# A change to a kernel

A Trainium2 kernel in Tile. Each change is traced through the code before it is run; then its result is given, and at the end why.

## The inputs

From the reference program:

~~~python
D_MODEL = 1024
BATCH = 1
SEQ = 512
DEPTH = 1
CHUNK = 64
CONV_CH = D_MODEL
CONV_WIDTH = 31
SG_WIDTH = D_MODEL
SG_HEADS = 8
SG_HEAD_DIM = SG_WIDTH // SG_HEADS
SG_BLOCK = 128
N_GROUPS = 4
EXPERTS_PER_GROUP = 8
N_EXPERTS = N_GROUPS * EXPERTS_PER_GROUP
TOP_K = 2
D_EXPERT = D_MODEL // 2
EXPERT_BLOCK = 256
IN_COLS = 2 * CONV_CH + 2 * SG_WIDTH + 2 * D_MODEL
EPS = 1e-6
DEPTH_2 = 2
N_META = 16
MIX_WIDTH = D_MODEL
ATTN_WIDTH = MIX_WIDTH // 2
CONV_WIDTH_2 = MIX_WIDTH - ATTN_WIDTH
HEAD_DIM = 64
N_Q_HEADS = ATTN_WIDTH // HEAD_DIM
N_KV_HEADS = 2
GROUP = N_Q_HEADS // N_KV_HEADS
KV_WIDTH = N_KV_HEADS * HEAD_DIM
CONV_GROUPS = 8
CONV_K = 3
WINDOW = 128
BLOCK = 128
LEAD_PAD = BLOCK - N_META
ROPE_THETA = 500000.0
ROT_DIM = HEAD_DIM // 4
D_FF = 4 * D_MODEL
IN_WIDTH = ATTN_WIDTH + 2 * KV_WIDTH + 3 * CONV_WIDTH_2
_drawn_inputs = setup_inputs
def setup_inputs(seed=0):
    out = dict(first_inputs(seed))
    for name, value in second_inputs(seed + 1).items():
        if name != "x":
            out[name + "_2"] = value
    return out
def setup_inputs(seed=0):
    import zlib
    import numpy as np
    out = dict(_drawn_inputs(seed))
    spreads = {}
    factors = {'sg_ln_g': 8.712,
     'b_sg': 18.482,
     'b_router_group': 50.854,
     'b_router_expert': 31.675,
     'sinks_2': 8.0,
     'conv_b': 3.312,
     'conv_ln_g': 5.864,
     'conv_ln_b': 6.898,
     'b_conv_out': 2.813,
     'sg_ln_b': 23.046,
     'b_sg_out': 3.339,
     'b_out': 3.79,
     'norm_ffn_g': 5.009}
    for name, (base, spread) in spreads.items():
        noise = np.random.default_rng([zlib.crc32(name.encode()), seed]).standard_normal(out[name].shape)
        drawn = base * np.exp(spread * noise) if base else spread * noise
        out[name] = __import__('jax').numpy.asarray(drawn.astype(out[name].dtype))
    for name, factor in factors.items():
        out[name] = (out[name] * factor).astype(out[name].dtype)
    return out
~~~

## The kernel

This version passes the check below. Parts that the changes do not touch are left out, as marked.

~~~python
from collections import deque
from contextlib import ExitStack
import numpy as np
import concourse.bacc as _bacc
import concourse.bass as bass
import concourse.tile as tile
from concourse import mybir
from concourse.bass import ds
from concourse.bass_utils import run_bass_kernel_spmd
F32 = mybir.dt.float32
F32R = mybir.dt.float32r
BF16 = mybir.dt.bfloat16
I32 = mybir.dt.int32
AF = mybir.ActivationFunctionType
ALU = mybir.AluOpType
AX = mybir.AxisListType
PSUM = bass.MemoryType.PSUM
D = 1024
KC = 8
T = 512
NT = 4
EPS = 1e-6
TAPS = 31
UNIT = 1024
NE = 32
NSTAT = 2
NHEAVY = 6
# ... lines 28 to 34 stand in the diff
        self.at, n = {}, 0
        for name, w in spec:
            self.at[name] = (n, w)
            n += w
        self.n = n
C1 = Cols([
    ("g_mix", 8), ("b_a1", 8), ("b_a2", 8), ("b_u", 8), ("b_ga", 8), ("b_gb", 8),
    ("conv_b", 8), ("cln_g", 8), ("cln_b", 8), ("b_co", 8), ("b_so", 8), ("b_out", 8),
    ("g_ffn", 8), ("g_fin", 8), ("g_sg", 8), ("conv_w", 8 * TAPS),
])
CS = Cols([
    ("ident", 128), ("tri", 128), ("ii", 64), ("eye32", 32), ("iota64", 64), ("iota128", 128), ("iota32", 32),
    ("g4", 4), ("e8", 8), ("sort", 32), ("cap", 32), ("off", 1), ("pid", 1), ("p64", 1),
])
C2 = Cols([("pre", 8), ("post", 8), ("mpre", 8), ("mpost", 8), ("ag", 4), ("cg", 4), ("cw", 12)])
class Stream:
    def __init__(self, nc, raw, parts, ahead):
        self.nc, self.raw, self.parts, self.ahead = nc, raw, parts, ahead
        self.todo, self.ready, self.split = deque(), deque(), 0
        self.late, self.lag = deque(), False
    def plan(self, *sources):
        self.todo.extend((s, True) for s in sources)
    def plan_raw(self, *sources):
        self.todo.extend((s, False) for s in sources)
    def _emit(self):
        nc = self.nc
        src, cut = self.todo.popleft()
        src = src() if callable(src) else src
        w = self.raw.tile([128, UNIT], F32, tag="raw", name="raw")
        nc.sync.dma_start(w, src)
        if not cut:
            self.ready.append((w, None))
            return
        hi = self.parts.tile([128, UNIT], F32R, tag="whi", name="whi")
        lo = self.parts.tile([128, UNIT], F32R, tag="wlo", name="wlo")
        nc.scalar.activation(hi, w, AF.Copy)
        self.late.append((lo, w, hi))
        if not self.lag:
            self.lower()
        self.ready.append((hi, lo))
        self.split += 1
    def lower(self):
        while self.late:
            lo, w, hi = self.late.popleft()
            self.nc.vector.tensor_tensor(lo, w, hi.bitcast(F32), op=ALU.subtract)
    def begin(self, n, parts):
        src, m = [self.todo.popleft()[0] for _ in range(n)], UNIT // parts
        w = [self.raw.tile([128, UNIT], F32, tag="raw", name="raw") for _ in range(n)]
        for _ in range(n):
            self.ready.append((self.parts.tile([128, UNIT], F32R, tag="whi", name="whi"),
                               self.parts.tile([128, UNIT], F32R, tag="wlo", name="wlo")))
            self.split += 1
        pieces = [(i, slice(j * m, j * m + m)) for j in range(parts) for i in range(n)]
        self.cuts = deque((w[i], self.ready[i], s) for i, s in pieces)
        return [lambda i=i, s=s: self.nc.sync.dma_start(w[i][:, s], src[i][:, s]) for i, s in pieces]
    def cut(self, n):
        for _ in range(n):
            w, (hi, lo), s = self.cuts.popleft()
            self.nc.scalar.activation(hi[:, s], w[:, s], AF.Copy)
            self.nc.vector.tensor_tensor(lo[:, s], w[:, s], hi[:, s].bitcast(F32), op=ALU.subtract)
    def get(self, ahead=None):
        self.prefetch(1 + (self.ahead if ahead is None else ahead))
        u = self.ready.popleft()
        if u[1] is not None:
            self.split -= 1
        return u
    def prefetch(self, n):
        while self.todo and (not self.ready or self.split < n and len(self.ready) - self.split < 6):
            self._emit()
class Kernel:
    def __init__(self, tc, a, dbg=None):
        self.tc, self.nc, self.a, self.dbg = tc, tc.nc, a, dbg or {}
        self.bg = deque()
    def run_bg(self, n):
        while n > 0 and self.bg:
            n -= self.bg.popleft()()
    def split(self, hi, lo, src):
        self.nc.scalar.activation(hi, src, AF.Copy)
        self.nc.vector.tensor_tensor(lo, src, hi.bitcast(F32), op=ALU.subtract)
    def mm3(self, out, whi, wlo, xhi, xlo, first, last):
# ... lines 115 to 177 left out
    def chunk(self, name, dt=F32):
        return self.ck.tile([128, T], dt, tag="ck", bufs=39, name=name)
    def bank(self, name, shape=(128, T)):
        return self.ps.tile(list(shape), F32, tag="bank", bufs=8, name=name)
    def block1(self, x1):
        nc, tc, a, ws = self.nc, self.tc, self.a, self.ws
        chunk, bank, col = self.chunk, self.bank, self.col
# ... lines 185 to 209 left out
        held = []
# ... lines 211 to 234 left out
        with ExitStack() as es:
            rp = es.enter_context(tc.tile_pool(name="rp1", bufs=1, side="right", reuse_waits="tile"))
            def tmp(name, dt=F32):
                return rp.tile([128, T], dt, tag="tmp", bufs=5, name=name)
            def small(name):
                return rp.tile([128, NT], F32, tag="small", bufs=4, name=name)
            act(rp.tile([128, 1], F32, name="soon"), self.eps, AF.Sqrt)
# ... lines 242 to 244 left out
            loads = [lambda c=c: nc.sync.dma_start(x1[c], a["xT"][c]) for c in range(KC)]
# ... lines 246 to 250 left out
            for c in range(KC):
                if c in (0, 4):
                    ws.cut(1)
                hi, lo = chunk("gh", F32R), chunk("gl", F32R)
                act(hi, x1[c], AF.Copy, scale=col("g_mix", c))
# ... lines 256 to 258 left out
                act(sq[c], x1[c], AF.Square)
                stt(lo, x1[c], col("g_mix", c), hi.bitcast(F32), op0=ALU.mult, op1=ALU.subtract)
# ... lines 261 to 266 left out
            rsb = chunk("rsb")
# ... lines 268 to 273 left out
            def rms_rows(diag):
# ... lines 275 to 277 left out
                act(rp.tile([128, 1], F32, name="early"), self.eps, AF.Sigmoid)
                bg.extend((1.3, lambda c=c: normed(c)) for c in range(KC))
                bg.append(first.pop())
            def normed(c):
                n, hl = tmp("xn"), (chunk("xnh", F32R), chunk("xnl", F32R))
                stt(n, x1[c], col("g_mix", c), rsb, op0=ALU.mult, op1=ALU.mult)
# ... lines 284 to 288 left out
            wst = rp.tile([128, 8, 128], F32, name="wst")
            rows = {}
            ones_r = rp.tile([2, 128], F32R, name="ones_r")
            act(ones_r, self.ones[:2], AF.Copy)
            ypad = TAPS - 1
            A, y = [None] * KC, x1
            def padded(name):
                return rp.tile([128, T + ypad], F32, tag="A", bufs=KC, name=name)
            def tap(c, i):
                s = A[c][:, i:i + T]
# ... lines 299 to 348 left out
            def cn_out(c):
                tt(y[c], y[c], state["r"], op=ALU.mult)
                act(y[c], y[c], AF.Silu, bias=col("cln_b", c), scale=col("cln_g", c))
                yn.append((chunk("yh", F32R), chunk("yl", F32R)))
# ... lines 353 to 371 left out
            for c in range(KC):
# ... lines 373 to 401 left out
                if c == 4:
                    for h in range(2):
                        def row(i, n=1):
                            return bass.AP(tensor=a["rows"].tensor, offset=a["rows"].offset + i * D + h * T, ap=[[0, n], [1, T]])
                        rows["v", h] = chunk("bv")[:2], chunk("bvh", F32R)[:2], chunk("bvl", F32R)[:2]
                        nc.gpsimd.dma_start(rows["v", h][0], row(0, 2))
                        for i in (1, 2):
                            rows[i, h] = chunk("sgr")[:2]
# ... lines 410 to 417 left out
            st = rp.tile([128, NT, 2, 6], F32, name="st")
            for h in range(2):
# ... lines 420 to 435 left out
                for t in range(NT):
                    v[t][h] = chunk("v")
# ... lines 438 to 441 left out
            mv = rp.tile([128, NT, 2], F32, name="mv")
# ... lines 443 to 457 left out
            sgb = [chunk("sgb") for _ in range(2)]
# ... lines 459 to 465 left out
            for c in range(KC):
                p = bank("p")
                products([p], xn)
                uc = chunk("u")
# ... lines 470 to 484 left out
            def head(h):
# ... lines 486 to 494 left out
                s[h] = chunk("sh", F32R), chunk("sl", F32R)
                lag(*s[h], sv)
            mixb = []
            def gate_b(c):
                p = bank("p")
                products([p], xn)
                mixb.append(chunk("gb") if c < 6 else padded("gb")[:, :T])
# ... lines 502 to 519 left out
            for c in range(KC):
                p = bank("p")
                products([p], xn)
                ga.append(chunk("ga"))
# ... lines 524 to 528 left out
            def conv_out(c, p):
                stt(ga[c], p, col("b_co", c), ga[c], op0=ALU.add, op1=ALU.mult)
                tt(mixb[c], mixb[c], ga[c], op=ALU.add)
                mix.append((chunk("mh", F32R), chunk("ml", F32R)))
# ... lines 533 to 541 left out
    def mixed(self, x1, mix, rp, rt):
        nc = self.nc
        wr = rp.tile([128, KC, 4 + NE], F32, name="wr")
        nc.sync.dma_start(wr, self.a["wr"])
        x = []
        for c in range(KC):
            x.append(self.chunk("x0"))
            nc.sync.dma_start(x[c], self.a["xT"][c])
        acc, hg = self.chunk("acc"), [None] * KC
        tok = rt.tile([128, NT, D], F32, name="tok")
        pl = [self.bank("pl") for _ in range(NT)]
        def tokens(c):
# ... lines 554 to 556 left out
            p = self.bank("pt")
# ... lines 558 to 565 left out
        for c in range(KC):
# ... lines 567 to 571 left out
            nc.vector.scalar_tensor_tensor(x1[c], p, self.col("b_out", c), x[c], op0=ALU.add, op1=ALU.add)
            hg[c] = self.chunk("hg")
            nc.vector.tensor_scalar(hg[c], x1[c], self.col("g_ffn", c), None, op0=ALU.mult)
            if c == 0:
                nc.scalar.activation(acc, x1[c], AF.Square)
            else:
                sq = self.chunk("sq")
                nc.scalar.activation(sq, x1[c], AF.Square)
                nc.vector.tensor_tensor(acc, acc, sq, op=ALU.add)
                tokens(c - 1)
            if c == KC - 2:
                nc.scalar.activation(rp.tile([128, 1], F32, name="warm"), self.eps, AF.Sqrt)
# ... lines 584 to 590 left out
    def router(self, acc, tok, pl, rp):
        nc, a = self.nc, self.a
        V, tt = nc.vector, nc.vector.tensor_tensor
        def new(name, *shape, dt=F32, pool=None):
            return (pool or rp).tile([128] + list(shape), dt, name=name)
        def keep(name, *shape, dt=F32):
            return new(name, *shape, dt=dt, pool=self.cp)
        def first(name, vals, m, iota, n):
            e = new(name + "_e", NT, n)
            tt(e, vals, m[:, :, None].to_broadcast([128, NT, n]), op=ALU.is_equal)
            io = iota[:, None, :].to_broadcast([128, NT, n])
            tt(e, e, io, op=ALU.mult)
# ... lines 603 to 605 left out
            tt(o, io, i[:, :, None].to_broadcast([128, NT, n]), op=ALU.is_equal)
# ... lines 607 to 616 left out
        for h in range(2):
            for t in range(NT):
                hh[t][h] = self.chunk("hh", F32R)
                nc.scalar.activation(hh[t][h], tok[:, t, h * 512:h * 512 + 512], AF.Copy, scale=r[:, t:t + 1])
        self.hh, self.hl = hh, hl
        def lower(h):
            for t in range(NT):
                hl[t][h] = self.chunk("hl", F32R)
# ... lines 625 to 642 left out
        A = []
# ... lines 644 to 647 left out
        A = [t.rearrange("p t g e -> p t (g e)") for t in A]
# ... lines 649 to 670 left out
        gt = [self.chunk("gt") for _ in range(2)]
# ... lines 672 to 706 left out
        def rows():
# ... lines 708 to 710 left out
            rwT = self.chunk("rwT")
# ... lines 712 to 722 left out
        def keys():
# ... lines 724 to 733 left out
            for i in range(2):
                kd.append(self.chunk("kd"))
                self.diag(kd[i], self.key[i], self.TT)
        def keys_rows(i):
            pb, kb = self.bank("pb"), self.chunk("keyb")
# ... lines 739 to 811 left out
    def setup(self, g):
        blocks, table = self.groups[g], self.rwp if g else self.rw
        nb = len(blocks)
        P = []
        for i in range(2):
            pt = self.chunk("P", F32R)[:, :2 * nb * 128].rearrange("p (t n) -> p t n", t=2)
            for b, ps in enumerate(blocks):
                n = len(ps)
                m = 128 // n
                io = self.cst("iota128", m)
                self.nc.vector.tensor_tensor(
                    pt[:, :, b * 128:b * 128 + 128].rearrange("p t (q j) -> p t q j", q=n),
                    io[:, None, None, :].to_broadcast([128, 2, n, m]),
                    table[:, 2 * i:2 * i + 2, ps[0]:ps[0] + n, None].to_broadcast([128, 2, n, m]), op=ALU.is_equal)
            P += [pt[:, 0], pt[:, 1]]
        self.xg[g] = [[self.chunk("xg", F32R) for _ in range(4)] for _ in blocks]
        self.onehot[g] = P
    def gather(self, g, *cs):
        blocks, P = self.groups[g], self.onehot[g]
        n = 128 * len(blocks)
        pg = [self.bank("pg") for _ in cs]
        for s, src in enumerate((self.hh, self.hl)):
            for p, c in zip(pg, cs):
                for t in range(NT):
                    self.nc.tensor.matmul(p[:, s * n:s * n + n], src[t][c // 4][:, (c % 4) * 128:(c % 4) * 128 + 128],
                                          P[t], start=t == 0, stop=t == NT - 1)
        for p, c in zip(pg, cs):
            for b, ps in enumerate(blocks):
                q = len(ps)
                dst = self.xg[g][b][c // 2].rearrange("p (c q s j) -> p c q s j", c=2, q=q, s=2)[:, c % 2]
                view = p[:, :2 * n].rearrange("p (s b q j) -> p b q s j", s=2, b=len(blocks), q=q)[:, b]
                self.nc.scalar.activation(dst, view, AF.Copy)
    def experts(self, x1, rp, rest):
        nc, ws = self.nc, self.ws
        V, mm = nc.vector, nc.tensor.matmul
        groups, xg, onehot = self.groups, self.xg, self.onehot
        wsl, hs, made = {}, {}, {}
        def setup_weights(g):
            table = self.rwp if g else self.rw
            pw = self.bank("pw")
            for b, ps in enumerate(groups[g]):
                m = 128 // len(ps)
                for q, p in enumerate(ps):
                    for t in range(NT):
                        mm(pw[q * m:q * m + m, b:b + 1], onehot[g][t][:, b * 128 + q * m:b * 128 + q * m + m].bitcast(F32),
                           table[:, t, NE + p:NE + p + 1], start=t == 0, stop=t == NT - 1)
            wsl[g] = rp.tile([128, 2], F32, tag="wsl", bufs=4, name="wsl")
            V.tensor_copy(wsl[g][:, :len(groups[g])], pw[:, :len(groups[g])])
        def gu(g, b, q, fill):
            pg, pu = self.bank("gate"), self.bank("up")
            light = len(groups[g][b]) == 2
            for j in range(8):
                hi, lo = ws.get()
                po = (pg, pu)[j % 2]
                for kk in range(2):
                    c = 2 * (j // 2) + kk
                    xt, s = xg[g][b][c // 2], slice(kk * 512, kk * 512 + 512)
                    if light:
                        xh = xt[:, kk * 256 + q * 128:kk * 256 + q * 128 + 128]
                    else:
                        xh, xl = xt[:, kk * 256:kk * 256 + 128], xt[:, kk * 256 + 128:kk * 256 + 256]
                    mm(po, xh, hi[:, s], start=c == 0, stop=False)
                    mm(po, xh, lo[:, s], start=False, stop=c == KC - 1 and light)
                    if not light:
                        mm(po, xl, hi[:, s], start=False, stop=c == KC - 1)
                fill(j)
            gs, us = self.chunk("gs"), self.chunk("us")
            nc.scalar.activation(gs, pg, AF.Copy)
            V.tensor_copy(us, pu)
            return gs, us
        def hidden(g, b, q, gs, us):
            light = len(groups[g][b]) == 2
            m, eye = (64, self.cst("ii")) if light else (128, self.ident)
            if light:
                t = self.bank("gT")
                pt = [t[:, :256], t[:, 256:]]
            else:
                pt = [self.bank("gT"), self.bank("uT")]
            for src, dst in zip((gs, us), pt):
                for f in range(4):
                    mm(dst[:, f * m:(f + 1) * m], src[:, f * 128:(f + 1) * 128], eye, start=True, stop=True)
            h = hs[g, b, q] = self.chunk("hs")[:, :4 * m]
            nc.scalar.activation(h, pt[0], AF.Silu)
            V.tensor_tensor(h, h, pt[1], op=ALU.mult)
        def to_tokens(g, b):
            ps = groups[g][b]
            base = rp.tile([128, 1], F32, tag="base", bufs=2, name="base")
            V.tensor_scalar(base, self.cst("pid" if len(ps) == 1 else "p64"), float(ps[0] * KEY), None, op0=ALU.add)
            pt = self.chunk("PT", F32R)
            V.tensor_scalar(pt, self.keyb[0], base, None, op0=ALU.is_equal)
            V.scalar_tensor_tensor(pt, self.keyb[1], base, pt.bitcast(F32), op0=ALU.is_equal, op1=ALU.add)
            return pt
        def down(g, b, final):
            n = len(groups[g][b])
            m = 128 // n
            pt = to_tokens(g, b)
            py = [self.bank("y0"), self.bank("y1")]
            for k in range(4):
                w = [ws.get(0 if final else None)[0] for _ in range(n)]
                if final and k == 3:
                    ws.prefetch(LATE)
                for h in range(2):
                    for q in range(n):
                        i = (h + q) % 2
                        mm(py[i][q * m:q * m + m], hs[g, b, q][:, k * m:k * m + m], w[q][:, i * 512:i * 512 + 512],
                           start=k == 0, stop=k == 3)
                slot(n)
            ys, wc = [], wsl[g][:, b:b + 1]
            for h in range(2):
                yh = rp.tile([128, T], F32R, tag="y", bufs=12, name="yh")
                yl = rp.tile([128, T], F32R, tag="y", bufs=12, name="yl")
                nc.scalar.activation(yh, py[h], AF.Copy, scale=wc)
                V.scalar_tensor_tensor(yl, py[h], wc, yh.bitcast(F32), op0=ALU.mult, op1=ALU.subtract)
                ys.append((yh, yl))
            return ys, pt
        def combine(batch, c):
            pc = self.bank("pc")
            last = len(batch) - 1
            for n, (ys, pt) in enumerate(batch):
                yh, yl = ys[c // 4]
                s = slice((c % 4) * 128, (c % 4) * 128 + 128)
                mm(pc, yh[:, s], pt, start=n == 0, stop=False)
                mm(pc, yl[:, s], pt, start=False, stop=n == last)
            V.tensor_tensor(x1[c], x1[c], pc, op=ALU.add)
        class Spread:
            def __init__(self):
                self.pieces, self.left, self.credit = deque(), 1, 0.0
            def put(self, pieces, slots, wait):
                self.pieces.extend(pieces)
                self.left, self.credit, self.wait = slots, 0.0, wait
            def slot(self, n=1):
                if self.pieces:
                    self.left -= n
                    self.wait -= n
                    if self.wait < 0:
                        self.credit += n * len(self.pieces) / max(self.left + n, 1)
                        self.run(int(self.credit + 1e-6))
            def run(self, n):
                for _ in range(min(n, len(self.pieces))):
                    self.credit -= 1
                    self.pieces.popleft()()
        gathers, combines = Spread(), Spread()
        def slot(n=1):
            gathers.slot(n)
            combines.slot(n)
        def later(batch):
            if batch:
                combines.run(99)
                combines.put([lambda c=c: combine(batch, c) for c in range(KC)], 32, 4)
        rest = deque(rest)
        batch, prev = [], None
        steps = self.steps(groups)
        n_gu = 0
        for i, (kind, g, b, q) in enumerate(steps):
            if kind == "down":
                final = i == len(steps) - 1
                if final:
                    later(batch)
                    batch = []
                    combines.run(len(combines.pieces) - 5)
# ... lines 972 to 983 stand in the diff
                if g + 1 < len(groups):
                    self.setup(g + 1)
                    ahead = sum(8 for s in steps[i:] if s[0] == "gu" and s[1] == g)
                    ahead += sum(4 * len(groups[s[1]][s[2]]) for s in steps[i:] if s[0] == "down" and s[1] < g)
                    ahead += sum(4 * len(ps) for ps in groups[g][:-1])
                    gathers.put([lambda g=g, c=c: self.gather(g + 1, c) for c in range(KC)]
                                + [lambda g=g: setup_weights(g + 1)], ahead - 1, 1)
                if n_gu == 1:
                    rest.appendleft(lambda: setup_weights(0))
            def fill(j):
                if j == 1 and prev:
                    hidden(*prev)
                if rest and (n_gu or j in (3, 5, 7)) and j > 1:
                    rest.popleft()()
                slot()
            prev = (g, b, q) + gu(g, b, q, fill)
            n_gu += 1
    def overflow(self, x1, rp):
        nc, tc = self.nc, self.tc
        V, mm = nc.vector, nc.tensor.matmul
        tt, ts, stt = V.tensor_tensor, V.tensor_scalar, V.scalar_tensor_tensor
        ctr = rp.tile([128, 1], F32, name="ctr")
        V.memset(ctr, 0.0)
        n = nc.values_load(self.ntot[0:1, 0:1], min_val=0, max_val=NE + 16)
        with tc.For_i(0, n, 1):
            def new(name, *shape, dt=F32):
                return rp.tile([128] + list(shape), dt, name=name)
            d, m, kk = new("od", NE), new("om", NE), new("ok", NE)
            ts(d, self.oov, ctr, -1.0, op0=ALU.subtract, op1=ALU.mult)
            tt(m, self.nov, d, op=ALU.is_gt)
            stt(m, d, 0.0, m, op0=ALU.is_ge, op1=ALU.mult)
            stt(kk, self.cst("iota32"), float(KEY), self.cst("cap"), op0=ALU.mult, op1=ALU.add)
            stt(kk, d, 128.0, kk, op0=ALU.mult, op1=ALU.add)
            key, ef, ei = new("okey", 1), new("oef", 1), new("oei", 1, dt=I32)
            stt(kk, kk, 1.0, m, op0=ALU.mult, op1=ALU.mult, accum_out=key)
            stt(m, m, 1.0, self.eo, op0=ALU.mult, op1=ALU.mult, accum_out=ef)
            V.tensor_copy(ei, ef)
            ts(ctr, ctr, 1.0, None, op0=ALU.add)
            e = nc.sync.value_load(ei[0:1, 0:1], min_val=0, max_val=NE - 1)
            io = rp.tile([128,128], F32, tag="y", bufs=12, name="oio")
            ts(io, self.cst("iota128"), key, None, op0=ALU.add)
            P, Pw, Pt = self.chunk("oP"), self.chunk("oPw"), self.chunk("oPt")
            for t in range(NT):
                s = slice(t * 128, t * 128 + 128)
                k0, k1 = (self.key[i][:, t:t + 1] for i in range(2))
                w0, w1 = (self.wts[i][:, t:t + 1] for i in range(2))
                ts(P[:, s], io, k0, None, op0=ALU.is_equal)
                stt(P[:, s], io, k1, P[:, s], op0=ALU.is_equal, op1=ALU.add)
                ts(Pw[:, s], io, k0, w0, op0=ALU.is_equal, op1=ALU.mult)
                ts(Pt[:, s], io, k1, w1, op0=ALU.is_equal, op1=ALU.mult)
            tt(Pw, Pw, Pt, op=ALU.add)
            pw = self.bank("pw")
            for t in range(NT):
                mm(pw[:, 0:1], Pw[:, t * 128:t * 128 + 128], self.ones[:, 0:1], start=t == 0, stop=t == NT - 1)
            wc = new("owc", 1)
            V.tensor_copy(wc, pw[:, 0:1])
            xs = []
            for q in range(2):
                p = self.bank("pg")
                for j in range(4):
                    o = p[:, j * 128:j * 128 + 128]
                    for t in range(NT):
                        for i, src in enumerate((self.hh, self.hl)):
                            mm(o, src[t][q][:, j * 128:j * 128 + 128].bitcast(F32), P[:, t * 128:t * 128 + 128],
                               start=t + i == 0, stop=t + i == NT)
                xs.append(self.chunk("ox"))
                V.tensor_copy(xs[q], p)
            pgu = [self.bank("gate"), self.bank("up")]
            def weights(j, h):
                w = self.chunk("ow")
                nc.sync.dma_start(w, self.a["we"][ds(e, 1), j].rearrange("o p n -> (o p) n")[:, h * 512:h * 512 + 512])
                return w
            for j in range(8):
                for h in range(2):
                    c = 2 * (j // 2) + h
                    mm(pgu[j % 2], xs[c // 4][:, (c % 4) * 128:(c % 4) * 128 + 128], weights(j, h),
                       start=c == 0, stop=c == KC - 1)
            gus, pT = [], []
            for i in range(2):
                gus.append(self.chunk("ogu"))
                V.tensor_copy(gus[i], pgu[i])
                pT.append(self.bank("oT"))
                for f in range(4):
                    mm(pT[i][:, f * 128:f * 128 + 128], gus[i][:, f * 128:f * 128 + 128], self.ident, start=True, stop=True)
            hid = self.chunk("oh")
            nc.scalar.activation(hid, pT[0], AF.Silu)
            tt(hid, hid, pT[1], op=ALU.mult)
            py = [self.bank("y0"), self.bank("y1")]
            for k in range(4):
                for h in range(2):
                    mm(py[h], hid[:, k * 128:k * 128 + 128], weights(8 + k, h), start=k == 0, stop=k == 3)
            base = new("obase", 1)
            ts(base, self.cst("pid"), key, None, op0=ALU.add)
            PT = self.chunk("oPT")
            ts(PT, self.keyb[0], base, None, op0=ALU.is_equal)
            stt(PT, self.keyb[1], base, PT, op0=ALU.is_equal, op1=ALU.add)
            ys = [self.chunk("oy") for _ in range(2)]
            for h in range(2):
                ts(ys[h], py[h], wc, None, op0=ALU.mult)
            for c in range(KC):
                pc = self.bank("pc")
                mm(pc, ys[c // 4][:, (c % 4) * 128:(c % 4) * 128 + 128], PT, start=True, stop=True)
                tt(x1[c], x1[c], pc, op=ALU.add)
    NM = 16
    N2 = 528
    MID = 272
    T2 = ([(0, 16), (16, 128), (144, 128)], [(272, 128), (400, 128)])
    def chunk2(self, name, dt=F32):
        return self.c2.tile([128, self.N2], dt, tag="c2", bufs=42, name=name)
    def pair(self, name):
        return self.p2.tile([128, 2, 512], F32, tag="mm", bufs=3, name=name)
    def b2(self, name):
        return self.p2.tile([128, 512], F32, tag="b", bufs=2, name=name)
    def half(self, meta, hf):
        return slice(self.MID, self.N2) if hf else slice(0 if meta else self.NM, self.MID)
    def tiles2(self, meta, hf):
        return self.T2[hf][(0 if meta or hf else 1):]
    def cols2(self, meta):
        return slice(0 if meta else self.NM, self.N2)
    def whole(self, ps, meta):
        if meta:
            n = self.N2 // 2
            return ps[:, :, :n], lambda t: t.rearrange("p (a n) -> p a n", a=2)
# ... lines 1107 to 1181 left out
    class Chain:
        def __init__(self, k, mean, meta, cols=None):
            self.k, self.mean, self.meta, self.cols = k, mean, meta, cols
            self.acc = [k.c2.tile([128, k.MID], F32, tag="acc", bufs=4, name="acc") for _ in range(2)]
# ... lines 1186 to 1191 left out
        def add(self, hf, src):
# ... lines 1193 to 1198 left out
            sq = k.c2.tile([128, k.MID], F32, tag="sq", bufs=2, name="sq")
# ... lines 1200 to 1202 left out
        def stats(self, hf):
# ... lines 1204 to 1206 left out
            pr, r = k.b2("pr"), k.c2.tile([128, 4], F32, tag="r", bufs=6, name="r")
# ... lines 1208 to 1221 left out
        def diag(self, hf, r, tiles):
            k, nc = self.k, self.k.nc
            self.d[hf] = d = k.c2.tile([128, k.MID], F32, tag="d", bufs=2, name="d")
# ... lines 1225 to 1238 left out
        def squares(k, r, meta):
            out, o = [], 0 if meta else 1
            for n in (3 - o, 2):
                t = k.c2.tile([128, 4], F32, tag="pw", bufs=4, name="pw")
# ... lines 1243 to 1246 left out
        def powers(self):
            k, nc = self.k, self.k.nc
            out = []
            for hf in range(2):
# ... lines 1251 to 1253 left out
                t = [k.c2.tile([128, 4], F32, tag="pw", bufs=4, name="pw") for _ in range(2)]
# ... lines 1255 to 1272 left out
    def block2(self, h, out):
# ... lines 1274 to 1294 left out
        of, op = C1.at["g_fin"][0], C2.at["pre"][0]
# ... lines 1296 to 1361 left out
        for l in range(2):
# ... lines 1363 to 1404 left out
            vtok, vmeta = self.chunk2("vtok"), self.c2.tile([128, 128], F32, tag="vm", bufs=1, name="vm")
# ... lines 1406 to 1421 left out
            yA = self.c2.tile([128, 4, N2], F32, tag="yA", bufs=1, name="yA")
            class Tile:
                pass
            def scores(u, j):
                if j == 0:
                    u.S, u.pT = [[None] * 2 for _ in range(2)], {}
                    u.sm = self.c2.tile([128, 4, 4, 2], F32, tag="sm", bufs=3, name="sm")
# ... lines 1429 to 1475 left out
            def tile(t):
                u = Tile()
                u.nq, u.q0 = 128, NM + t * 128
                u.k0 = 0 if t == 0 else u.q0 - 128
                u.ncol = 144 if t == 0 else 256
                u.m0 = 256 - u.ncol
                own = vtok[:, t * 128:t * 128 + 128]
                if t == 0:
                    u.blocks = [(0, NM, vmeta), (NM, 128, own)]
                else:
                    u.blocks = [(0, 128, vtok[:, t * 128 - 128:t * 128]), (128, 128, own)]
                return u
# ... lines 1488 to 1706 left out
    on = (d < 16)[:, None]
# ... lines 1708 to 1730 left out
def pack(i):
# ... lines 1732 to 1735 left out
    cols = lambda v: v.reshape(-1, 128).T
    o = {}
    o["xT"] = np.ascontiguousarray(f("x")[0].T.reshape(KC, 128, T))
# ... lines 1739 to 1769 left out
    o["metaT"] = f("meta_tokens_2").T.reshape(KC, 128, 16)
# ... lines 1771 to 1790 left out
def body(tc, a):
    nc = tc.nc
    with ExitStack() as es:
        k = Kernel(tc, a)
        cp = es.enter_context(tc.tile_pool(name="cp", bufs=1))
        raw = es.enter_context(tc.tile_pool(name="raw", bufs=8))
        parts = es.enter_context(tc.tile_pool(name="parts", bufs=5))
# ... lines 1798 to 1808 left out
        with ExitStack() as e1:
            k.ck = e1.enter_context(tc.tile_pool(name="ck", bufs=1))
            k.ps = e1.enter_context(tc.tile_pool(name="ps", bufs=1, space=PSUM))
            mix = k.block1(x2)
            with tc.tile_pool(name="rs", bufs=1, side="right", reuse_waits="tile") as rs:
                with tc.tile_pool(name="rt", bufs=1, side="right", reuse_waits="tile") as rt:
# ... lines 1815 to 1817 left out
                with tc.tile_pool(name="rp", bufs=1, side="right", reuse_waits="tile") as rp:
                    k.experts(x2, rp, rest)
        k.c2 = es.enter_context(tc.tile_pool(name="c2", bufs=1, reuse_waits="tile"))
        k.p2 = es.enter_context(tc.tile_pool(name="p2", bufs=1, space=PSUM, reuse_waits="tile"))
        k.block2(h, a["out"])
def kernel(**inputs):
# ... lines 1824 to 1826 left out
    a["out"] = nc.dram_tensor("out_0", [KC, 128, T], F32, kind="ExternalOutput").ap()
# ... lines 1828 to 1830 left out
    return np.ascontiguousarray(r.results[0]["out_0"].reshape(D, T).T)[None]
~~~

## The check

Each version is built for the chip and then run in the instruction-level simulator with its race detector on. The run must end, and the outputs must be finite and agree with the reference within bounds. A version can fail by a data race, a semaphore race, a deadlock, NaN or inf, wrong values, a read of memory that it has not written, or a refusal by the build. The simulator fills memory that was never written with NaN and refuses most reads of bytes that still belong to an earlier tile. Tile gives a tile its slot at its first write; tiles of one tag take their slots in the order in which the code first writes them, while other ready work may be reordered; a deadlock over slots is found when the kernel is built. The race detector takes semaphore waits and drains, with what follows from them, as order. Queue order serves between TensorE's matmuls and transposes, except in the row-tile case below; on another engine it does not order a compute instruction's write after an earlier compute instruction's read, whatever the distance. It also counts as data races, when nothing orders them, two engines on one PSUM bank and 32-partition quadrant, reads included; two matmuls from different row tiles of one tiling mode into one bank and quadrant; and two Pool instructions in which different Q7 cores both read or both write the same 16 partitions, the cores being counted from each operand's start partition. A wait on an engine's compute instruction covers its earlier compute instructions. Most reads of SBUF or PSUM bytes last written under another tensor's name are refused, padding included.

## Change 1, to the kernel above

~~~diff
--- before.py
+++ after.py
@@ -28,7 +28,7 @@
 KEY = 1024
 EARLY = 3
 STEP = 0.66
-LATE = 2
+LATE = 1
 LOWER = 3
 class Cols:
     def __init__(self, spec):
@@ -972,12 +972,14 @@
                     hidden(*prev)
                     combines.run(len(combines.pieces) - 3)
                 batch.append(down(g, b, final))
+                if final:
+                    combines.run(99)
+                    self.overflow(x1, rp)
                 if len(batch) == 2 or final:
                     later(batch)
                     batch = []
                 if final:
                     combines.run(99)
-                    self.overflow(x1, rp)
                 continue
             if n_gu == 1 or n_gu > 1 and b == q == 0:
                 gathers.run(99)
~~~

### Trace

1. The diff, hunk by hunk.
- Hunk 1: `LATE` goes from 2 to 1. Its only printed use is `ws.prefetch(LATE)` in `down`; it touches tags "raw" (8 slots), "whi" and "wlo" (5 each).
- Hunk 2: on the final step, `combines.run(99)` and `self.overflow(x1, rp)` now run directly after `down`, before `later(batch)` and the last `combines.run(99)`. Touched: tag "ck" (39 slots), tag "y" (12), PSUM tag "bank" (8), `x1`.

2. `LATE`. `prefetch(n)` emits while `not self.ready or self.split < n and ...`. With n = 1 it stops after one split unit instead of two. Do later weights go missing? `get` calls `prefetch` before `popleft`, and `not self.ready` forces an emit. One hi/lo pair fewer is held across the loop, and the order of `todo` is unchanged.

3. State at the final step. `later(batch)` queues 8 combines for the earlier batch, if it is non-empty, and `batch = []` follows. `combines.run(len - 5)` leaves 5 and `combines.run(len - 3)` leaves 3; the lines between are partly left out. In `down`, `slot(n)` runs 4 times. For n = 1 nothing runs. For n = 2 the credit stays below 1. The new `combines.run(99)` issues the 3 left, so the earlier batch is fully issued before the loop.

4. The final batch. `later(batch)` captures the one-element list in its lambdas. `batch = []` rebinds only the outer name, because `batch` is a parameter of `later`. The last `combines.run(99)` issues c = 0..7 after the loop. Is the sum unchanged? The loop does `tt(x1[c], x1[c], pc, op=ALU.add)` and `combine` does the same add. `overflow` reads `hh`, `hl`, `key`, `wts` and `keyb`, and reads `x1` only in that add. The two contributions swap order, which changes fp32 rounding only.

5. Reads moved behind the loop. `combine` reads `yh`, `yl` and `pt`. `yh` is written by the activation in `down`, `yl` by the `scalar_tensor_tensor`, and `pt` by `to_tokens`. All are written under their own names before the loop. They stay live through it, so their slots cannot be handed to loop tiles.

6. Tag "y". The final batch holds 4 tiles across the loop (h = 0, 1; hi and lo). The earlier batch's tiles, at most 8, have their last readers issued in step 3. The loop needs one slot, `oio`. 4 + 1 = 5 of 12.

7. Tag "bank". `py` of the final `down` is read by the activation and the VectorE op, both before the loop, so no bank is newly held. The loop takes pw, 2 pg, 2 pgu, 2 oT, 2 py and 8 pc, each released after its reader. The `pc` tiles after the loop are fresh tiles, first written with `start=n == 0`, which is true for n = 0, so stale written-bits are cleared.

8. Tag "ck": does the extra live `pt` exhaust 39 slots? Held through the loop: `hh` 8, `hl` 8, `keyb` 2, and now `PT` 1, making 19. `xg`, `P` and `hs` of the last group have their last readers in `gu`, `setup_weights` and `down`, all before the loop. The body allocates oP, oPw, oPt (3), ox (2), ow (16 + 8), ogu (2), oh, oPT and oy (2), 35 in all, so slots must be recycled inside the body. Only 20 are free, but each `ow` dies after one matmul, and P, Pw and Pt are dead after the gather. The live peak is about ox 2 + ogu 2 + one ow, or oy 2 + oPT + oh, which is under 10. Whether `gt`, `rwT` or `kd` stay live is in lines left out; those 5 would still leave 15 free.

9. Zero, one and many trips. With n = 0 the body is skipped, and the combines read only pre-loop tiles. On later trips the loop tiles recycle only released slots, and step 5 keeps `PT` and the four y tiles unreleased. No `ws.get` occurs in the body, so the stream is unaffected. `x1[c]` is updated on VectorE inside the loop and again after it, the same tile read and written, which Tile orders with a wait.

10. Weighing. No fault follows from the printed lines. The riskiest new access is `mm(pc, yh[:, s], pt, ...)` after the loop, reading "ck" and "y" tiles whose tags rotate inside it. It is closed by `bufs=39` and `bufs=12` against the counts in steps 6 and 8. The remaining risk is a slot deadlock at build from longer lifetimes across the loop. The forecast is a pass.

Verdict before the run: it passes the check (chance of passing: 80 in 100).

### Result

The version deadlocked.

~~~text
DeadlockException: Deadlock detected!
Tile oP_9584 (needed by I-9546, BassTileLoopBlock from kernel.py::1010) is waiting for a slot of tag 'ck' of pool 'ck' (bufs=39); only 19 of that tag's slots are held (by PT_9473, hh_3400, hh_3402, hh_3404, hh_3406, hh_3408, hh_3410, hh_3412, hh_3414, hl_3538, hl_3540, hl_3542, hl_3544, hl_3546, hl_3548, hl_3550, hl_3552, keyb_3985, keyb_4025), but this control-flow block can't start until as many are free as its body uses.
If the tiles on a line above must be live at the same time, raise bufs= for their tag or give some of them another tag.
  line 1830, in kernel: with tile.TileContext(nc) as tc:
~~~

## Trying a fix

The loop block wants a slot of tag "ck" for `oP`. Only 19 of 39 are held: 8 `hh`, 8 `hl`, 2 `keyb` and `PT`. The block still cannot start, so its body takes more than the 20 free ones; step 8 counted a live peak under 10 instead. In the passing order the final combines preceded `overflow`, so `PT` had no reader left and likely 18 were held, leaving 21. The moved `self.overflow(x1, rp)` keeps `PT` alive across the loop, because `combine` reads it afterwards. A repair can give that slot back. `PT` is made only from `keyb`, which the loop keeps anyway, and a constant, so the final one can be built after the loop. A larger `bufs` costs space, and the body may take the added slot too.

~~~diff
--- before.py
+++ after.py
@@ -905,5 +905,5 @@
             n = len(groups[g][b])
             m = 128 // n
-            pt = to_tokens(g, b)
+            pt = None if final else to_tokens(g, b)
             py = [self.bank("y0"), self.bank("y1")]
             for k in range(4):
@@ -976,4 +976,5 @@
                     combines.run(99)
                     self.overflow(x1, rp)
+                    batch[-1] = (batch[-1][0], to_tokens(g, b))
                 if len(batch) == 2 or final:
                     later(batch)
~~~

With the final `PT` first written after the loop, the named holders fall to 18, which leaves 21 slots as the earlier order likely did. The four "y" tiles still cross the loop, and its body needs one of that tag for `oio`: 5 of 12. `batch[-1]` is replaced before `later(batch)`, so no `combine` sees None. The remaining risk is another tag's block demand, hidden by this deadlock; a pass is the likelier outcome. Chance of passing: 88 in 100.

The patched version passed the check.

The run confirms that building the final `PT` after the loop lets the block start, with the `LATE` change and the early `overflow` kept; the patched version was not run on a chip. The failed build shows that the body uses more than 20 slots. In the patched version the 18 `hh`, `hl` and `keyb` tiles, which the body reads, leave at most 21, so the body uses 21 if its use is the same in both builds. The 18 held in the earlier order is an inference. The patch cures the fault. It gives up building that `PT` ahead of the loop, so the final combines wait for it there.

## Why change 1 failed

The rule that decides comes from the message: as it puts it, this control-flow block can't start until as many slots of the tag are free as its body uses, and here `PT`, which is read after the loop, cannot give its slot back while the block waits. The passing kernel was protected because every `combine` was issued before `self.overflow(x1, rp)`, so no `PT` had a reader behind the loop. The body's exact need is not printed.

On a chip. The build stops while the instructions are being ordered, so no program exists and nothing reaches a chip.

The trace in hindsight. Step 8 reached the place and listed the held tiles, the 35 body tiles and the 20 free slots correctly. It then closed on a live peak "which is under 10". It assumed without checking that a loop body needs only its smallest live set.

The printed code showed the risk. `overflow` makes 35 `self.chunk` allocations, more than the slots left free in either order. That the earlier order built was no evidence for one free slot fewer, and the change takes that slot with a tile the body never reads and cannot release.

The remark that five more live tiles "would still leave 15 free" is right as arithmetic, but taking 15 as enough rests on the same assumption. Step 10 rightly named a slot deadlock at build as the remaining risk, but it leaned on the same count when it called the access after the loop "closed by `bufs=39`". Step 3 was wrong, without effect on the outcome, that lines between the two `combines.run` calls are left out: only `hidden(*prev)` stands there, and the diff prints it.

To carry over. When a change keeps one more tile of a tag live across a `tc.For_i` or another control-flow block, for instance by moving its last reader behind the block, compare the tag's free slots at the block's entry with the count in the passing version, not with the body's minimal live set. If the body allocates more tiles of that tag than are free, one more held tile can stop the block from starting.
